# A change to a kernel

A Trainium2 kernel in Tile for eight cores. Each change is traced through the code before it is run; then its result is given, and at the end why.

## The inputs

From the reference program:

~~~python
D_MODEL = 1024
BATCH = 1
SEQ = 256
DEPTH = 1
DEC_BATCH = 1
DEC_SEQ = 1024
PAST_LEN = 256
GRID_W = 64
MIX_WIDTH = D_MODEL
CONV_WIDTH = MIX_WIDTH // 2
SSD_WIDTH = MIX_WIDTH - CONV_WIDTH
SSD_HEAD_DIM = 64
SSD_HEADS = SSD_WIDTH // SSD_HEAD_DIM
SSD_GROUPS = 2
HEADS_PER_GROUP = SSD_HEADS // SSD_GROUPS
D_STATE = 128
CHUNK = 128
KSIZE = 3
D_FF = 2816
N_MOD = 6
EPS = 1e-6
SSD_CONV_CH = SSD_WIDTH + 2 * SSD_GROUPS * D_STATE
D_IN_PROJ = 3 * CONV_WIDTH + 2 * SSD_WIDTH + 2 * SSD_GROUPS * D_STATE + 2 * SSD_HEADS
kernel_name = "hybrid_shortconv_ssd_convffn_diffusion_step"
_drawn_inputs = setup_float32
def setup_float32(seed: int = 0) -> dict:
    key = jax.random.key(0)
    ks = jax.random.split(key, 32)
    f32 = jnp.float32
    nrm = lambda k, shp, s: jax.random.normal(k, shp, f32) * s
    dt0 = jnp.exp(jax.random.uniform(ks[14], (DEPTH, 2, SSD_HEADS), f32, np.log(1e-3), np.log(1e-1)))
    return {
        "x_prompt": nrm(ks[0], (BATCH, SEQ, D_MODEL), 1.0),
        "x_sample": nrm(ks[1], (DEC_BATCH, DEC_SEQ, D_MODEL), 1.0),
        "state_ssd_fwd": nrm(ks[2], (DEC_BATCH, DEPTH, SSD_HEADS, SSD_HEAD_DIM, D_STATE), 0.5),
        "state_ssd_bwd": nrm(ks[3], (DEC_BATCH, DEPTH, SSD_HEADS, SSD_HEAD_DIM, D_STATE), 0.5),
        "c": nrm(ks[4], (DEC_BATCH, D_MODEL), 1.0),
        "c_ctx": nrm(ks[5], (D_MODEL,), 1.0),
        "g_norm1": 1.0 + nrm(ks[6], (DEPTH, D_MODEL), 0.02),
        "g_norm2": 1.0 + nrm(ks[7], (DEPTH, D_MODEL), 0.02),
        "w_ada": nrm(ks[8], (DEPTH, D_MODEL, N_MOD * D_MODEL), 0.5 * D_MODEL ** -0.5),
        "b_ada": nrm(ks[9], (DEPTH, N_MOD * D_MODEL), 0.02),
        "w_in": nrm(ks[10], (DEPTH, D_MODEL, D_IN_PROJ), D_MODEL ** -0.5),
        "w_conv_short": nrm(ks[11], (DEPTH, KSIZE, CONV_WIDTH), KSIZE ** -0.5),
        "w_conv_ssd": nrm(ks[12], (DEPTH, KSIZE, SSD_CONV_CH), KSIZE ** -0.5),
        "b_conv_ssd": nrm(ks[13], (DEPTH, SSD_CONV_CH), 0.02),
        "dt_bias": jnp.log(jnp.expm1(dt0)),
        "a_log": jnp.log(jax.random.uniform(ks[15], (DEPTH, 2, SSD_HEADS), f32, 1.0, 16.0)),
        "d_skip": 1.0 + nrm(ks[16], (DEPTH, SSD_HEADS), 0.1),
        "g_ssd_norm": 1.0 + nrm(ks[17], (DEPTH, SSD_WIDTH), 0.02),
        "w_out": nrm(ks[18], (DEPTH, MIX_WIDTH, D_MODEL), MIX_WIDTH ** -0.5),
        "w_up": nrm(ks[19], (DEPTH, D_MODEL, 2 * D_FF), D_MODEL ** -0.5),
        "w_ffn_conv": nrm(ks[20], (DEPTH, KSIZE, KSIZE, 2 * D_FF), KSIZE ** -1.0),
        "b_ffn_conv": nrm(ks[21], (DEPTH, 2 * D_FF), 0.02),
        "w_down": nrm(ks[22], (DEPTH, D_FF, D_MODEL), D_FF ** -0.5),
        "g_final": 1.0 + nrm(ks[23], (D_MODEL,), 0.02),
    }
def setup_float32(seed=0):
    import zlib
    import numpy as np
    out = dict(_drawn_inputs(seed))
    spreads = {}
    factors = {'g_norm2': 8.0, 'd_skip': 3.871, 'g_ssd_norm': 8.0, 'b_ffn_conv': 8.0, 'g_final': 2.9}
    for name, (base, spread) in spreads.items():
        noise = np.random.default_rng([zlib.crc32(name.encode()), seed]).standard_normal(out[name].shape)
        drawn = base * np.exp(spread * noise) if base else spread * noise
        out[name] = __import__('jax').numpy.asarray(drawn.astype(out[name].dtype))
    for name, factor in factors.items():
        out[name] = (out[name] * factor).astype(out[name].dtype)
    return out
def setup_inputs():
    return {k: jnp.asarray(v).astype(jnp.bfloat16) for k, v in setup_float32(0).items()}
~~~

## The kernel

This version passes the check below. Parts that the changes do not touch are left out, as marked.

~~~python
from contextlib import ExitStack
from concourse import mybir
import concourse.bass as bass
from concourse.masks import make_identity
from concourse.libnrt import PhysicalAddress
from concourse.replica_groups import get_dma_mask_from_physical, logical_to_physical_core_id
bf = mybir.dt.bfloat16
f32 = mybir.dt.float32
AF = mybir.ActivationFunctionType
OP = mybir.AluOpType
AX = mybir.AxisListType
ALL = ("core_a", "core_b", "hbm")
G = [list(range(8))]
# ... lines 14 to 28 left out
def kernel(tc, ins, outs):
    nc = tc.nc
    V, A, P, T, SP = nc.vector, nc.scalar, nc.gpsimd, nc.tensor, nc.sync
    pid = nc.partition_id()
    grp = pid // 4
    def dep(later, earlier):
        tc.add_manual_dep(later.ins, earlier.ins.name,
                          mybir.DependencyInfo(mybir.DependencyClass.Sync, mybir.DependencyReason.DATA), reason="")
    def bcast(dst, src, stream=None, **kw):
        with tc.collective(replica_groups=G, shared_outs=[dst], sems=1, stream=stream) as cc:
            (s,) = cc.sems
            inc = cc.remote_dma_broadcast_einops(dst, src, remote_sem=s, **kw)
            cc.wait_inc(s, inc, acquire=[dst])
    ET = mybir.EngineType
    with tc.manual_schedule(engines={ET.PE, ET.DVE, ET.Activation, ET.SP, ET.Pool}), \
            tc.sbuf_pool(name="sb", bufs=1) as pool, \
            tc.tile_pool(name="ps", bufs=8, space=bass.MemoryType.PSUM) as psp:
# ... lines 46 to 48 left out
        def sb(shape, dt, name):
            return pool.tile(shape, dt, name=name)
        def sc_(shape, dt, name):
            return pool2.tile(shape, dt, name=name)
        cnt = [0]
        def ps(shape, dt=f32):
            cnt[0] += 1
            return psp.tile(shape, dt, name=f"p{cnt[0]}", tag="ps")
        cl = sb([128, 2], bf, "cl")
        xs_t = sb([128, 1024], bf, "xs_t")
        xp_t = sc_([32, 1024], bf, "xp_t")
        A.dma_start(out=xp_t[:], in_=ins["x_prompt"][0])
        A.dma_start(out=xs_t[:], in_=ins["x_sample"][0])
        rowh = sb([16, 128], bf, "rowh")
        P.memset(rowh[:], 0.0)
        SP.dma_start(out=cl[:, 0:1], in_=ins["c"][0].unsqueeze(1))
        SP.dma_start(out=cl[:, 1:2], in_=ins["c_ctx"][:].unsqueeze(1))
        wada0 = sc_([128, 2048], bf, "wada0")
        SP.dma_start(out=wada0[:], in_=ins["w_ada"][0][:, 0:2048])
        rowg = sb([72, 128], bf, "rowg")
        SP.dma_start(out=rowg[0:48], in_=ins["b_ada"][0].rearrange("(t p) -> t p", p=128))
        SP.dma_start(out=rowg[48:56], in_=ins["g_norm1"][0].rearrange("(t p) -> t p", p=128))
# ... lines 71 to 77 left out
        SP.dma_start(out=wi[:, :, 384:400], in_=wiv[:, :, 3072:3088])
        SP.dma_start(out=rowg[56:64], in_=ins["g_norm2"][0].rearrange("(t p) -> t p", p=128))
        SP.dma_start(out=rowg[64:72], in_=ins["g_final"][:].rearrange("(t p) -> t p", p=128))
# ... lines 81 to 84 left out
        idn = sb([128, 128], bf, "idn")
# ... lines 86 to 89 left out
        SP.dma_start(out=rowh[0:3, 0:64].rearrange("t (w q) -> t w q", w=4), in_=bcv[:, :, bass.ds(pid, 1), :].rearrange("t w u q -> t w (u q)"))
        SP.dma_start(out=rowh[0:3, 64:128], in_=ins["w_conv_ssd"][0][:, bass.ds(pid * 64, 64)])
        bbv = ins["b_conv_ssd"][:, 512:1024].rearrange("t (w r q) -> t w r q", w=4, r=8)
        SP.dma_start(out=rowh[3:4, 0:64].rearrange("t (w q) -> t w q", w=4), in_=bbv[:, :, bass.ds(pid, 1), :].rearrange("t w u q -> t w (u q)"))
        SP.dma_start(out=rowh[3:4, 64:128], in_=ins["b_conv_ssd"][:, bass.ds(pid * 64, 64)])
        SP.dma_start(out=rowh[4:7, 64:128], in_=ins["w_conv_short"][0])
        SP.dma_start(out=rowh[7:15, 64:128], in_=ins["g_ssd_norm"][0].rearrange("(r q) -> r q", r=8))
        small = sb([128, 5], bf, "small")
        SP.dma_start(out=small[:, 0:2], in_=ins["dt_bias"][0].rearrange("a b -> (a b)").partition_broadcast(128))
        SP.dma_start(out=small[:, 2:4], in_=ins["a_log"][0].rearrange("a b -> (a b)").partition_broadcast(128))
        SP.dma_start(out=small[:, 4:5], in_=ins["d_skip"][0].partition_broadcast(128))
        st_t = sb([64, 2, 128], bf, "st_t")
        SP.dma_start(out=st_t[:, 0, :], in_=ins["state_ssd_fwd"][0, 0, 0])
        SP.dma_start(out=st_t[:, 1, :], in_=ins["state_ssd_bwd"][0, 0, 0])
# ... lines 104 to 109 left out
        junkS = sb([128, 1024], bf, "junkS")
        tS = sb([128, 1024], bf, "tS")
        sc = sb([128, 2], bf, "sc")
        A.activation(out=sc[:], in_=cl[:], func=AF.Silu)
        A.activation(out=junkS[:], in_=xs_t[:], func=AF.Square, accum_out=ss1[:, 0:1])
        V.scalar_tensor_tensor(out=tS[0:32], in0=xp_t[:], scalar=1.0, in1=xp_t[:], op0=OP.mult, op1=OP.mult, accum_out=ss1[0:32, 1:2])
        ms1 = sb([128, 2], f32, "ms1")
        rs1 = [sb([128, 1], f32, f"rs1{i}") for i in range(2)]
        V.tensor_scalar(out=ms1[0:32, 1:2], in0=ss1[0:32, 1:2], scalar1=1.0 / 1024, scalar2=EPS, op0=OP.mult, op1=OP.add)
        P.tensor_tensor(out=rs1[1][0:32], in0=ms1[0:32, 1:2], in1=mhalf[0:32], op=OP.pow)
        V.tensor_scalar(out=ms1[:, 0:1], in0=ss1[:, 0:1], scalar1=1.0 / 1024, scalar2=EPS, op0=OP.mult, op1=OP.add)
        P.tensor_tensor(out=rs1[0][:], in0=ms1[:, 0:1], in1=mhalf[:], op=OP.pow)
        xn_s = sc_([128, 1024], bf, "xn_s")
        xn_p = sc_([32, 1024], bf, "xn_p")
        V.tensor_scalar(out=xn_p[:], in0=xp_t[:], scalar1=rs1[1][0:32], scalar2=None, op0=OP.mult)
        V.tensor_scalar(out=xn_s[:], in0=xs_t[:], scalar1=rs1[0][:], scalar2=None, op0=OP.mult)
        hPr = sb([128, 8, 256], bf, "hPr")
        hSr = [sb([128, 8, 512], bf, f"hSr{i}") for i in range(2)]
# ... lines 128 to 131 left out
        g1, g2, gf = gall[:, 48:56], gall[:, 56:64], gall[:, 64:72]
        modall = sb([128, 48, 2], f32, "modall")
# ... lines 134 to 141 left out
        def ada_sum(part, t0, t1):
            n = t1 - t0
            V.tensor_reduce(out=modall[:, t0:t1, :].rearrange("p t c -> p (t c)"), in_=adag[part][:].rearrange("p r f -> p f r"), axis=AX.X, op=OP.add)
            V.tensor_tensor(out=modall[:, t0:t1, :], in0=modall[:, t0:t1, :], in1=bada[:, t0:t1].unsqueeze(2).to_broadcast([128, n, 2]), op=OP.add)
        with tc.collective(replica_groups=G, shared_outs=[hPr[:], adag[0][:], hSr[0][:], hSr[1][:]], sems=4, stream="c1") as cc:
            ada_mm(0, 0, 16, wada0)
            i1 = cc.remote_dma_broadcast_einops(adag[0][:], adap[0][:], remote_sem=cc.sems[1], repeat="R p f -> S p R f")
            pt = ps([128, 8, 32], bf)
# ... lines 150 to 152 left out
            i0 = cc.remote_dma_broadcast_einops(hPr[:], hoP[:].rearrange("p k t -> p (k t)"), remote_sem=cc.sems[0], repeat="R p f -> S p R f")
            pt = ps([128, 8, 128], bf)
# ... lines 155 to 158 left out
            i2 = cc.remote_dma_broadcast_einops(hSr[0][:], hoS[:, 0].rearrange("p k t -> p (k t)"), remote_sem=cc.sems[2], repeat="R p f -> S p R f")
            i3 = cc.remote_dma_broadcast_einops(hSr[1][:], hoS[:, 1].rearrange("p k t -> p (k t)"), remote_sem=cc.sems[3], repeat="R p f -> S p R f")
            idf = sb([16, 16], f32, "idf")
            make_identity(nc, idf[:])
            ones = sb([128, 128], bf, "ones")
            P.memset(ones[:], 1.0)
            tri = sb([128, 2, 128], bf, "tri")
            neg = sb([128, 2, 2, 128], bf, "neg")
# ... lines 167 to 173 left out
            rowb = sb([24, 128], bf, "rowb")
# ... lines 175 to 187 left out
            cc.wait_inc(cc.sems[0], i0, acquire=[hPr[:]])
            cc.wait_inc(cc.sems[1], i1, acquire=[adag[0][:]])
            cc.wait_inc(cc.sems[2], i2, acquire=[hSr[0][:]])
            cc.wait_inc(cc.sems[3], i3, acquire=[hSr[1][:]])
# ... lines 192 to 196 left out
        V.scalar_tensor_tensor(out=s1[:], in0=modall[:, 8:16, :], scalar=1.0, in1=g1.unsqueeze(2).to_broadcast([128, 8, 2]), op0=OP.add, op1=OP.mult)
# ... lines 198 to 213 left out
        for i, off in enumerate((0, 1536, 512, 1024)):
            d_ = load_wi(i + 1, off)
# ... lines 216 to 220 left out
        hall = sb([128, 16], f32, "hall")
# ... lines 222 to 224 left out
        dgd = sb([128, 64], bf, "dgd")
        def ffn_small_loads():
            for i in range(2):
                for dj in range(3):
                    for di in range(3):
                        SP.dma_start(out=roww[i * 33 + di * 11:i * 33 + di * 11 + 11, dj * 32:dj * 32 + 32],
                                     in_=ins["w_ffn_conv"][0][di, dj:dj + 1, bass.ds(pid * 352 + i * 2816, 352)].rearrange("u (t c) -> (u t) c", c=32))
# ... lines 232 to 247 left out
        wo = sc_([128, 8, 1024], bf, "wo")
        wu = sb([128, 8, 704], bf, "wu")
        hcb = sc_([128, 1280], bf, "hcb")
        zs = sc_([128, 1280], bf, "zs")
        gbb = sc_([64, 1280], bf, "gbb")
        def seg(t, i, lo=0, hi=128, off=0):
            return t[lo:hi, off:off + 1024].rearrange("p (r h t) -> p r h t", r=8, h=2)[:, :, i - 1, :]
        def proj(ct, i):
            pp = ps([128, 256 if i == 0 else 512])
            for k in range(8):
                rhs = hsc[:, k, 1024:1280] if i == 0 else hscv[:, k, :, i - 1, :]
                T.matmul(out=pp[:], lhsT=wi[:, k, ct * 128:(ct + 1) * 128], rhs=rhs, start=(k == 0), stop=(k == 7))
            return pp if i == 0 else pp[:].rearrange("p (r t) -> p r t", r=8)
# ... lines 261 to 274 left out
        csegs = [(preP, gcP, 0, 1024, 256), (preS, gcS, 0, 0, 512), (preS, gcS, 512, 512, 512)]
        bcseg = [(1024, 1280), (0, 1024)]
        qs = sb([128, 10, 2], f32, "qs")
        dah = sb([128, 2, 10, 2], bf, "dah")
        with tc.collective(replica_groups=G, shared_outs=[dtag[:], bcA[:], adag[1][:]], sems=4, stream="c2") as cc:
# ... lines 280 to 294 left out
            j0 = cc.remote_dma_broadcast_einops(dtag[:], dto[:], remote_sem=cc.sems[0], repeat="R p f -> S p R f")
            cc.wait_inc(cc.sems[0], j0, acquire=[dtag[:]])
# ... lines 297 to 303 left out
            d_ = SP.dma_start(out=wada1[:], in_=ins["w_ada"][0][:, 2048:6144])
            dep(d_, evp[0])
            xpj = sb([128, 256], bf, "xpj")
# ... lines 307 to 327 left out
            pb0 = proj(1, 0)
            for i, (pre, _, o, g0, n) in enumerate(csegs):
                pp = ps([128, n])
                for t in range(3):
                    T.matmul(out=pp[:], lhsT=dg_ssd[:, t, :], rhs=pre[:, o + t:o + t + n], start=(t == 0), stop=(t == 2))
                cva = A.activation(out=act[:, g0:g0 + n], in_=pp[:], func=AF.Silu, bias=hall[:, 3:4])
                if i == 0:
                    j1 = cc.remote_dma_broadcast_einops(bcA[:, :, 1024:1280], act[0:64, 1024:1280], remote_sem=cc.sems[1], repeat="R (w p) t -> S (R p) w t", sizes={"w": 4, "p": 16})
            j2 = cc.remote_dma_broadcast_einops(bcA[:, :, 0:1024], act[0:64, 0:1024], remote_sem=cc.sems[2], repeat="R (w p) t -> S (R p) w t", sizes={"w": 4, "p": 16})
            evac_b(0, pb0)
            evac_b(1, proj(1, 1))
            pcs = ps([128, 10, 2])
            for d in range(2):
                for i in range(2):
                    T.matmul(out=pcs[:, :, d], lhsT=tri[:, d, :], rhs=dah[:, i, :, d], start=(i == 0), stop=(i == 1))
            V.tensor_tensor(out=qs[:], in0=pcs[:], in1=lndt[:], op=OP.subtract)
            evac_b(2, proj(1, 2))
            ada_mm(1, 16, 48, wada1)
            j3 = cc.remote_dma_broadcast_einops(adag[1][:], adap[1][:], remote_sem=cc.sems[3], repeat="R p f -> S p R f")
            cc.wait_inc(cc.sems[1], j1, acquire=[bcA[:, :, 1024:1280]])
            cc.wait_inc(cc.sems[2], j2, acquire=[bcA[:, :, 0:1024]])
            cc.wait_inc(cc.sems[3], j3, acquire=[adag[1][:]])
        for lo, r0 in ((64, 512), (0, 0)):
            for rr_ in range(0, 8, 4):
                d_ = SP.dma_start(out=wo[lo:lo + 64, rr_:rr_ + 4], in_=ins["w_out"][0][r0 + rr_ * 64:r0 + rr_ * 64 + 256].rearrange("(r p) n -> p r n", r=4))
                dep(d_, cva)
        for t in range(3):
            V.tensor_scalar(out=dg_sh[64:128, t, :], in0=idn[64:128, 64:128], scalar1=hall[64:128, 4 + t:5 + t], scalar2=None, op0=OP.mult)
        V.tensor_scalar(out=dgd[64:128, :], in0=idn[64:128, 64:128], scalar1=smf[64:128, 4:5], scalar2=None, op0=OP.mult)
        def evac_c(i, pp):
            A.activation(out=dst(gbb, None, i, 0, 64), in_=pp[0:64], func=AF.Copy)
            V.tensor_tensor(out=dst(gcS, gcP, i, 64, 128, 1), in0=pp[64:128], in1=dst(hcb, None, i, 64, 128), op=OP.mult)
        E = sc_([128, 10, 2, 128], bf, "E")
        Dm = sc_([128, 10, 2, 128], bf, "Dm")
        Gm = sc_([128, 10, 128], bf, "Gm")
        cend = sb([128, 10, 2], f32, "cend")
        dmp = [hSr[0][:, 2 * i:2 * i + 2, :].rearrange("p a b -> p (a b)").bitcast(f32).rearrange("p (c d l) -> p c d l", c=2, d=2) for i in range(2)]
        xtok = sc_([128, 10, 64], bf, "xtok")
        xd = sc_([128, 10, 2, 64], bf, "xd")
        stF = sc_([128, 2, 10, 64], f32, "stF")
        stB = sc_([128, 2, 10, 64], bf, "stB")
        Btok = sc_([128, 10, 128], bf, "Btok")
        Mm = sc_([128, 10, 128], bf, "Mm")
        CE = E
        catP = sc_([128, 8, 32], bf, "catP")
        catS = wada0[:, 0:1024].rearrange("p (r t) -> p r t", r=8)
        catv = [catP[:], catS[:, 0:4], catS[:, 4:8]]
        groups = ((8, 10), (0, 4), (4, 8))
        prs = {}
        def csrow(c0):
            pr = ps([128, 2, 2, 128])
            for c in range(c0, c0 + 2):
                for d in range(2):
                    for i in range(2):
                        T.matmul(out=pr[:, c - c0, d, :], lhsT=dah[:, i, c, d:d + 1].to_broadcast([128, 128]), rhs=tri[:, d, :], start=(c == c0 and d == 0 and i == 0), stop=False, skip_group_check=True)
            A.activation(out=E[:, c0:c0 + 2], in_=pr[:], func=AF.Exp)
# ... lines 384 to 394 stand in the diff
        for c0 in (8, 0, 2, 4, 6):
            csrow(c0)
        evac_c(0, proj(2, 0))
        pt = ps([128, 10, 64], bf)
        for c in range(10):
            T.transpose(pt[:, c, :], act[64:128, c * 128:(c + 1) * 128], idn[64:128, 64:128])
        V.tensor_copy(xtok[:], pt[:])
        dec = sb([128, 10, 2], f32, "dec")
        dte = sb([128, 10, 2], f32, "dte")
        V.tensor_tensor(out=dte[:], in0=cend[:], in1=qs[:], op=OP.subtract)
        A.activation(out=dte[:], in_=dte[:], func=AF.Exp)
        A.activation(out=dec[:], in_=cend[:], func=AF.Exp)
        def btok(c0, c1):
            pt = ps([128, c1 - c0, 128], bf)
            for c in range(c0, c1):
                T.transpose(pt[:, c - c0, :], bdyn(grp, c * 128, (c + 1) * 128), idn[:])
            A.activation(out=Btok[:, c0:c1], in_=pt[:], func=AF.Copy)
# ... lines 412 to 425 stand in the diff
        def ce(c0, c1):
            P.tensor_tensor(out=CE[:, c0:c1], in0=E[:, c0:c1], in1=bdyn(grp + 2, c0 * 128, c1 * 128).rearrange("p (c l) -> p c l", l=128).unsqueeze(2).to_broadcast([128, c1 - c0, 2, 128]), op=OP.mult)
        def gmul(c0, c1):
            P.tensor_tensor(out=Gm[:, c0:c1], in0=Dm[:, c0:c1, 0, :], in1=Dm[:, c0:c1, 1, :], op=OP.add)
        pqs = {}
        def gmat(i):
            c0, c1 = groups[i]
            pqs[i] = ps([128, c1 - c0, 128])
            for c in range(c0, c1):
                T.matmul(out=pqs[i][:, c - c0, :], lhsT=bdyn(grp, c * 128, (c + 1) * 128), rhs=bdyn(grp + 2, c * 128, (c + 1) * 128), start=True, stop=True)
        def pmm(i):
            c0, c1 = groups[i]
            V.tensor_tensor(out=Mm[:, c0:c1], in0=pqs[i][:], in1=Gm[:, c0:c1], op=OP.mult)
        pcv = (preP[0:64, 0:256], preS[0:64, 0:512], preS[0:64, 512:1024])
        def pps(i):
            _, gcx, o, g0, n = csegs[i]
            pp = ps([64, n])
            for t in range(3):
                T.matmul(out=pp[:], lhsT=dg_sh[64:128, t, :], rhs=gcx[64:128, o + t:o + t + n], start=(t == 0), stop=(t == 2))
            A.activation(out=pcv[i], in_=pp[:], func=AF.Copy)
        adds = {}
        def addm(c0, c1):
            pq = ps([128, c1 - c0, 2, 64])
            for c in range(c0, c1):
                T.matmul(out=pq[:, c - c0].rearrange("p d q -> p (d q)"), lhsT=Btok[:, c, :], rhs=xd[:, c].rearrange("p d q -> p (d q)"), start=True, stop=True)
            adds.update({c: pq[:, c - c0] for c in range(c0, c1)})
        rcP = sc_([128, 8, 32], bf, "rcP")
        sq = sc_([128, 8, 32], bf, "sq")
        rcS = sc_([128, 8, 128], bf, "rcS")
        gm = modall[:, 16:24, :]
# ... lines 456 to 574 stand in the diff
            pg_ = ps([128, 256])
            for j in range(4):
                for k in range(2):
                    for l in range(2):
                        T.matmul(out=pg_[32 * j:32 * j + 32, k * 128:(k + 1) * 128], lhsT=gmh[:, l, i, j * 2 + k, 1:2].to_broadcast([128, 32]), rhs=idn[:], start=(l == 0), stop=(l == 1), tile_position=(0, 32 * j))
            ev = [(growP[i][:], pg_)]
            for h in range(2):
                pg_ = ps([128, 512])
                for k in range(4):
                    for l in range(2):
                        T.matmul(out=pg_[:, k * 128:(k + 1) * 128], lhsT=gmh[:, l, i, h * 4 + k, 0:1].to_broadcast([128, 128]), rhs=idn[:], start=(l == 0), stop=(l == 1))
                ev.append((growS[i][:, h * 512:(h + 1) * 512], pg_))
            return ev
        def gate_evac(ev):
            for o_, p_ in ev:
                A.activation(out=o_, in_=p_[:], func=AF.Copy)
        rr = sb([128, 4], f32, "rr")
        def rsq(dst_, src_, scale):
            V.tensor_scalar(out=dst_, in0=src_, scalar1=scale, scalar2=EPS, op0=OP.mult, op1=OP.add)
            return P.tensor_tensor(out=dst_, in0=dst_, in1=mhalf[0:dst_.shape[0]], op=OP.pow)
        x1P = sb([128, 256], bf, "x1P")
        x1S = sb([128, 1024], bf, "x1S")
        tP = sb([128, 256], bf, "tP")
        aS = sb([128, 1024], bf, "aS")
        ss2 = sb([128, 4], f32, "ss2")
        ss3 = sb([128, 3], f32, "ss3")
        def blocksum(col):
            pb = ps([128, 1])
            T.matmul(out=pb[:], lhsT=blkf[:], rhs=col, start=True, stop=True)
            return pb
# ... lines 605 to 610 stand in the diff
        def build_dgp(lo, hi):
            for m_ in range(lo, hi):
# ... lines 613 to 680 stand in the diff
        for g_ in range(3):
            A.activation(out=aS[:, hsl[g_]], in_=pO[g_][0][:], func=AF.Copy)
            A.activation(out=x1S[:, hsl[g_]], in_=pO[g_][1][:], func=AF.Copy, scale=rsd[:, 0:1])
        for g_ in range(3):
            V.tensor_tensor(out=tS[:, hsl[g_]], in0=x1S[:, hsl[g_]], in1=aS[:, hsl[g_]], op=OP.add)
            V.tensor_tensor(out=tS[:, hsl[g_]], in0=tS[:, hsl[g_]], in1=growS[0][:, hsl[g_]], op=OP.mult)
            V.tensor_tensor(out=x1S[:, hsl[g_]], in0=tS[:, hsl[g_]], in1=xs_t[:, hsl[g_]], op=OP.add)
            A.activation(out=junkS[:, hsl[g_]], in_=x1S[:, hsl[g_]], func=AF.Square, accum_out=ss3[:, g_:g_ + 1])
        V.tensor_reduce(out=ss2[:, 0:1], in_=ss3[:], axis=AX.X, op=OP.add)
        rsq(rr[:, 0:1], ss2[:, 0:1], 1.0 / 1024)
        scr.close()
        pool3 = scr2.enter_context(tc.sbuf_pool(name="sb3", bufs=1))
        def sb3(shape, dt, name):
            return pool3.tile(shape, dt, name=name)
        dgr = sb([128, 128], bf, "dgr")
        V.tensor_scalar(out=dgr[:], in0=idn[:], scalar1=rr[:, 0:1], scalar2=None, op0=OP.mult)
        def up_p(n):
            t, i = n // 2, n % 2
            m, col = MT[t], i * 352 + t * 128
            pp = ps([128, 256])
            for k in range(8):
                T.matmul(out=pp[0:m], lhsT=wu[:, k, col:col + m], rhs=hPv[:, k], start=(k == 0), stop=(k == 7))
            return A.activation(out=gridP[0:m, n, 1:257], in_=pp[0:m], func=AF.Copy)
        MT = (128, 128, 96)
        pw = ps([96, 66], bf)
        T.transpose(pw[:], roww[:], idn[0:66, 0:66])
        tapw = sb([96, 66], bf, "tapw")
        V.tensor_copy(tapw[:], pw[:])
        pt = ps([64, 2, 128], bf)
        for d in range(2):
            T.transpose(pt[:, d, :], fin[:, d, :], idn[:])
        finT = sb([64, 2, 128], bf, "finT")
        V.tensor_copy(finT[:], pt[:])
        up_p(0)
        up_p(1)
        pts = [ps([128, 8, 64]), ps([128, 4, 64]), ps([128, 4, 64])]
        for pt_, h, ks in ((pts[0], 0, range(8)), (pts[1], 1, range(4)), (pts[2], 1, range(4, 8))):
            for k in ks:
                T.matmul(out=pt_[:, k - ks[0], :], lhsT=x1S[:, k * 128:(k + 1) * 128], rhs=dgr[:, h * 64:h * 64 + 64], start=True, stop=True)
        def ev_s(h, k0_, k1_, pt_):
            n = k1_ - k0_
            V.tensor_tensor(out=ho2S[:, h, k0_:k1_], in0=pt_[:], in1=s2[:, k0_:k1_, 0:1].to_broadcast([128, n, 64]), op=OP.mult)
            V.tensor_tensor(out=ho2S[:, h, k0_:k1_], in0=ho2S[:, h, k0_:k1_], in1=b2[:, k0_:k1_, 0:1].to_broadcast([128, n, 64]), op=OP.add)
        ev_s(0, 0, 8, pts[0])
        for k in range(4):
            affine(A, ho2S[:, 1, k, :], pts[1][:, k, :], s2[:, k, 0:1], b2[:, k, 0:1])
        ev_s(1, 4, 8, pts[2])
        m1 = cc6.remote_dma_broadcast_einops(hSr[0][:], ho2S[:, 0].rearrange("p k t -> p (k t)"), remote_sem=cc6.sems[1], repeat="R p f -> S p R f")
        m2 = cc6.remote_dma_broadcast_einops(hSr[1][:], ho2S[:, 1].rearrange("p k t -> p (k t)"), remote_sem=cc6.sems[2], repeat="R p f -> S p R f")
        wst = sb([96, 2, 3, 11, 32], bf, "wst")
        P.tensor_tensor(out=wst[:].rearrange("p a b c d -> p (a b c) d"), in0=blk[0:96, 0:32].unsqueeze(1).to_broadcast([96, 66, 32]), in1=tapw[:].unsqueeze(2).to_broadcast([96, 66, 32]), op=OP.mult)
        cc6.wait_inc(cc6.sems[1], m1, acquire=[hSr[0][:]])
        cc6.wait_inc(cc6.sems[2], m2, acquire=[hSr[1][:]])
        cx6.close()
        wd = sb3([128, 8, 3, 1024], bf, "wd")
        wdv = ins["w_down"][0].rearrange("(r q) n -> r q n", r=8)
# ... lines 737 to 748 left out
        with tc.collective(replica_groups=G, shared_outs=[ractP[:], ractS[:], finA[:], yPA[:]], sems=6, stream="c7") as cc:
# ... lines 750 to 765 left out
            nf = cc.remote_dma_broadcast_einops(finA[:], finT[:].rearrange("p d n -> p (d n)"), remote_sem=cc.sems[4], repeat="R p f -> S p R f")
            cc.wait_inc(cc.sems[4], nf, acquire=[finA[:]])
            np_ = cc.remote_dma_broadcast_einops(ractP[:].rearrange("p r t f -> p r (t f)"), actP[:].rearrange("p r t f -> p r (t f)"), remote_sem=cc.sems[3], rearrange="R p S f -> S p R f")
            cc.wait_inc(cc.sems[3], np_, acquire=[ractP[:]])
# ... lines 770 to 793 left out
            def conv_s(n):
# ... lines 795 to 798 left out
                for h in range(2):
# ... lines 800 to 805 left out
                    g0 = h * 512
# ... lines 807 to 811 left out
                if i == 1:
                    ns = cc.remote_dma_broadcast_einops(ractS[0:m, t], actS[0:m, t], remote_sem=cc.sems[t], rearrange="R p S f -> S p R f")
                    cc.wait_inc(cc.sems[t], ns, acquire=[ractS[0:m, t]])
            for n in range(6):
                af = up_s(n)
                if n == 0:
                    for t_, nn in enumerate(MT):
                        for r in range(0, 8, 2):
                            d_ = SP.dma_start(out=wd[0:nn, r:r + 2, t_, :], in_=wdv[r:r + 2, t_ * 128:t_ * 128 + nn, :].rearrange("r q n -> q r n"))
# ... lines 821 to 846 left out
            pb = blocksum(ss2[:, 1:2])
            rsq(rr[:, 1:2], pb[:], 1.0 / 1024)
            V.scalar_tensor_tensor(out=yP[:], in0=x2P[:], scalar=rr[:, 1:2], in1=gfP[:], op0=OP.mult, op1=OP.mult)
            q0 = cc.remote_dma_broadcast_einops(yPA[:], yP[:], remote_sem=cc.sems[5], repeat="R p f -> S p R f")
            cc.wait_inc(cc.sems[5], q0, acquire=[yPA[:]])
# ... lines 852 to 858 left out
        for g_, (a, b) in enumerate(cg):
# ... lines 860 to 863 left out
        V.tensor_reduce(out=ss2[:, 0:1], in_=ss3[:], axis=AX.X, op=OP.add)
        rsq(rr[:, 0:1], ss2[:, 0:1], 1.0 / 1024)
        V.tensor_tensor(out=x2S[:], in0=x2S[:], in1=gfS[:], op=OP.mult)
# ... lines 867 to 869 left out
        with tc.collective(replica_groups=G, shared_outs=[hSr[0][:], hSr[1][:]], sems=4, stream="c8") as cc:
            cc.wait_entry_barrier(synchronizes=[hSr[0][:], hSr[1][:]])
            for arm in tc.SwitchCoreId([ET.Pool], n=128):
                rank = arm.logical % 8
                peers = [PhysicalAddress.from_phys(logical_to_physical_core_id(arm.logical - rank + r, arm.node_id_4), node_id=arm.pa.node_id) for r in range(8)]
                if rank:
                    root = peers[0]
                    for c in range(4):
                        cc.remote_dma(yC[c][:, rank], yS[:, ysl[c]], remote_sem=cc.sems[c], pid=root.pnc, routing_id=root.rid,
                                      dma_engine_mask=get_dma_mask_from_physical(arm.pa.phys, root.phys))
                else:
                    tot = sum(bin(get_dma_mask_from_physical(q.phys, arm.pa.phys)).count("1") for q in peers[1:])
                    for c in range(4):
                        cc.wait_inc(cc.sems[c], tot, acquire=[yC[c]])
        SP.dma_start(out=outs[1][0][0:128, :], in_=yS[:])
# ... lines 885 to 887 left out
~~~

## The check

Each version is built for the chip and then run in the instruction-level simulator with its race detector on. The run must end, and the outputs must be finite and agree with the reference within bounds. A version can fail by a data race, a semaphore race, a deadlock, NaN or inf, wrong values, a read of memory that it has not written, or a refusal by the build. The simulator fills memory that was never written with NaN and refuses most reads of bytes that still belong to an earlier tile. Tile gives a tile its slot at its first write; tiles of one tag take their slots in the order in which the code first writes them, while other ready work may be reordered; a deadlock over slots is found when the kernel is built.

## Change 1, to the kernel above

~~~diff
--- before.py
+++ after.py
@@ -384,11 +384,11 @@
             V.tensor_copy(cend[:, c0:c0 + 2, 0], pr[:, :, 0, 127])
             V.tensor_copy(cend[:, c0:c0 + 2, 1], pr[:, :, 1, 0])
             prs[c0] = pr
+        def mask_pe(c0):
+            T.matmul(out=prs[c0][:].rearrange("p a b c -> p (a b c)"), lhsT=idn[:], rhs=neg[:].rearrange("p a b c -> p (a b c)"), start=False, stop=True, skip_group_check=True)
         def mask(c0):
-            pr = prs[c0]
-            T.matmul(out=pr[:].rearrange("p a b c -> p (a b c)"), lhsT=idn[:], rhs=neg[:].rearrange("p a b c -> p (a b c)"), start=False, stop=True, skip_group_check=True)
             dtmp = dmp[c0 // 2 % 2]
-            V.tensor_tensor(out=dtmp, in0=pr[:], in1=qs[:, c0:c0 + 2, :].unsqueeze(3).to_broadcast([128, 2, 2, 128]), op=OP.subtract)
+            V.tensor_tensor(out=dtmp, in0=prs[c0][:], in1=qs[:, c0:c0 + 2, :].unsqueeze(3).to_broadcast([128, 2, 2, 128]), op=OP.subtract)
             A.activation(out=Dm[:, c0:c0 + 2], in_=dtmp, func=AF.Exp)
         def bdyn(w, a_, b_):
             return bcA[:, bass.ds(w, 1), a_:b_].rearrange("p u t -> p (u t)")
@@ -412,14 +412,6 @@
         def xdm(c0, c1):
             n = c1 - c0
             V.tensor_tensor(out=xd[:, c0:c1], in0=xtok[:, c0:c1].unsqueeze(2).to_broadcast([128, n, 2, 64]), in1=dte[:, c0:c1].unsqueeze(3).to_broadcast([128, n, 2, 64]), op=OP.mult)
-        def fold_g(r, e):
-            g_, w_ = hall[64:128, 7 + r:8 + r], wo[64:128, r, :]
-            if e is A:
-                A.activation(out=w_, in_=w_, func=AF.Copy, scale=g_)
-            elif e is V:
-                V.tensor_scalar(out=w_, in0=w_, scalar1=g_, scalar2=None, op0=OP.mult)
-            else:
-                P.tensor_tensor(out=w_, in0=w_, in1=g_.to_broadcast([64, 1024]), op=OP.mult)
         def warm(t_, n, cnt_):
             for _ in range(cnt_):
                 T.matmul(out=t_, lhsT=idn[:, 0:t_.shape[0]], rhs=ones[:, 0:1].to_broadcast([128, n]), start=True, stop=True)
@@ -456,119 +448,6 @@
         b2 = modall[:, 24:32, :]
         fin = sb([128, 2, 64], bf, "fin")
         fint = sb([128, 2, 64], f32, "fint")
-        with tc.collective(replica_groups=G, shared_outs=[rcP[:], rcS[:]], sems=2, stream="c4") as cc:
-            def cat_a(i):
-                _, _, _, g0, n = csegs[i]
-                td = catv[i].shape[2]
-                P.tensor_tensor(out=catv[i][0:64], in0=pcv[i].rearrange("p (r t) -> p r t", t=td), in1=gbb[:, g0:g0 + n].rearrange("p (r t) -> p r t", t=td), op=OP.mult)
-            def ymm(i, w=0):
-                _, gcx, o, g0, n = csegs[i]
-                c0, c1 = groups[i]
-                pq = ps([128, c1 - c0, 128])
-                warm(pq[:, 0:2].rearrange("p c l -> p (c l)"), 256, w)
-                T.matmul(out=pq[64:128].rearrange("p c l -> p (c l)"), lhsT=dgd[64:128, :], rhs=act[64:128, g0:g0 + n], start=True, stop=False, skip_group_check=True)
-                for c in range(c0, c1):
-                    mm = [(xtok[:, c, :], Mm[:, c, :])]
-                    if c != 8:
-                        mm.append((stB[:, 0, c, :], CE[:, c, 0, :]))
-                    if c != 9:
-                        mm.append((stB[:, 1, c, :], CE[:, c, 1, :]))
-                    for j, (l, r) in enumerate(mm):
-                        T.matmul(out=pq[64:128, c - c0, :], lhsT=l, rhs=r, start=False, stop=(j == len(mm) - 1), skip_group_check=True)
-                return pq
-            def cat_y(i, pq):
-                _, gcx, o, g0, n = csegs[i]
-                td = catv[i].shape[2]
-                return V.tensor_tensor(out=catv[i][64:128], in0=pq[64:128].rearrange("p c l -> p (c l)").rearrange("p (r t) -> p r t", t=td), in1=zs[64:128, g0:g0 + n].rearrange("p (r t) -> p r t", t=td), op=OP.mult)
-            ce(8, 10)
-            mask(8)
-            xdm(8, 10)
-            btok(8, 10)
-            gmul(8, 10)
-            ce(0, 4)
-            ce(4, 8)
-            gmat(0)
-            addm(8, 10)
-            xdm(0, 4)
-            mask(0)
-            pmm(0)
-            A.activation(out=stB[:, 0, 9, :], in_=adds[8][:, 0, :], func=AF.Copy)
-            A.activation(out=stB[:, 1, 8, :], in_=adds[9][:, 1, :], func=AF.Copy)
-            pps(0)
-            btok(0, 4)
-            y0 = ymm(0)
-            mask(2)
-            xdm(4, 8)
-            yo = cat_y(0, y0)
-            cat_a(0)
-            k0 = cc.remote_dma_broadcast_einops(rcP[:], catP[:], remote_sem=cc.sems[0], rearrange="R p S f -> S p R f")
-            wuv = ins["w_up"][0].rearrange("(k p) n -> p k n", p=128)
-            for i in range(2):
-                for k in range(0, 8, 4):
-                    d_ = SP.dma_start(out=wu[:, k:k + 4, i * 352:i * 352 + 352], in_=wuv[:, k:k + 4, bass.ds(pid * 352 + i * 2816, 352)])
-                    dep(d_, yo)
-            ffn_small_loads()
-            btok(4, 8)
-            pc1 = proj(2, 1)
-            mask(4)
-            mask(6)
-            pt = ps([128, 2, 64], bf)
-            for d in range(2):
-                T.transpose(pt[:, d, :], st_t[:, d, :], idn[0:64, 0:64])
-            V.tensor_copy(stF[:, 0, 0, :], pt[:, 0, :])
-            V.tensor_copy(stF[:, 1, 7, :], pt[:, 1, :])
-            A.activation(out=fint[:, 0, :], in_=adds[8][:, 0, :], func=AF.Copy, scale=dec[:, 9, 0:1])
-            A.activation(out=fint[:, 1, :], in_=adds[9][:, 1, :], func=AF.Copy, scale=dec[:, 8, 1:2])
-            V.tensor_tensor(out=fin[:, 0, :], in0=adds[9][:, 0, :], in1=fint[:, 0, :], op=OP.add)
-            V.tensor_tensor(out=fin[:, 1, :], in0=adds[8][:, 1, :], in1=fint[:, 1, :], op=OP.add)
-            addm(0, 4)
-            addm(4, 8)
-            evac_c(1, pc1)
-            pc2 = proj(2, 2)
-            fold_g(0, P)
-            gmul(0, 8)
-            fold_g(1, P)
-            def rec(i):
-                for d, c, nx in ((0, i, i + 1), (1, 7 - i, 6 - i)):
-                    V.scalar_tensor_tensor(out=stF[:, d, nx, :], in0=stF[:, d, c, :], scalar=dec[:, c, d:d + 1], in1=adds[c][:, d, :], op0=OP.mult, op1=OP.add)
-            rec(0)
-            rec(1)
-            evac_c(2, pc2)
-            pps(1)
-            gmat(1)
-            for i in range(2, 7):
-                rec(i)
-                if i == 2:
-                    A.activation(out=stB[:, 0, 0:4, :], in_=stF[:, 0, 0:4, :], func=AF.Copy)
-                    A.activation(out=stB[:, 1, 4:8, :], in_=stF[:, 1, 4:8, :], func=AF.Copy)
-            pps(2)
-            gmat(2)
-            A.activation(out=stB[:, 0, 4:8, :], in_=stF[:, 0, 4:8, :], func=AF.Copy)
-            A.activation(out=stB[:, 1, 0:4, :], in_=stF[:, 1, 0:4, :], func=AF.Copy)
-            cat_a(1)
-            cat_a(2)
-            pmm(1)
-            pmm(2)
-            for r in range(2, 6):
-                fold_g(r, A)
-            y1 = ymm(1, 4)
-            ada_sum(1, 16, 48)
-            cat_y(1, y1)
-            y2 = ymm(2)
-            cat_y(2, y2)
-            k1 = cc.remote_dma_broadcast_einops(rcS[:], catS, remote_sem=cc.sems[1], rearrange="R p S f -> S p R f")
-            s2 = sb([128, 8, 2], f32, "s2")
-            gt = modall[:, 40:48, :]
-            gmh = sb([128, 2, 2, 8, 2], bf, "gmh")
-            for i, g_ in enumerate((gm, gt)):
-                V.tensor_copy(gmh[:, 0, i], g_)
-                V.tensor_tensor(out=gmh[:, 1, i], in0=g_, in1=gmh[:, 0, i], op=OP.subtract)
-            V.scalar_tensor_tensor(out=s2[:], in0=modall[:, 32:40, :], scalar=1.0, in1=g2.unsqueeze(2).to_broadcast([128, 8, 2]), op0=OP.add, op1=OP.mult)
-            cc.wait_inc(cc.sems[0], k0, acquire=[rcP[:]])
-            V.tensor_tensor(out=sq[64:128, :, 0:32], in0=rcP[64:128], in1=rcP[64:128], op=OP.mult)
-            fold_g(6, V)
-            fold_g(7, V)
-            cc.wait_inc(cc.sems[1], k1, acquire=[rcS[:]])
         growS = [sb([128, 1024], bf, f"growS{i}") for i in range(2)]
         growP = [sb([128, 256], bf, f"growP{i}") for i in range(2)]
         def gate_rows(i):
@@ -605,6 +484,8 @@
         ho2P = sb([128, 8, 32], bf, "ho2P")
         ho2S = sb([128, 2, 8, 64], bf, "ho2S")
         sqs = sc_([128, 8, 128], bf, "sqs")
+        gP = sc_([128, 8, 32], bf, "gP")
+        gS = Mm[:, 0:8]
         rsd = sb([128, 2], f32, "rsd")
         aP = sc_([128, 256], bf, "aP")
         dgp = sb([128, 18, 128], bf, "dgp")
@@ -613,68 +494,175 @@
                 n_, j = m_ // 3, m_ % 3
                 t, i = n_ // 2, n_ % 2
                 P.tensor_tensor(out=dgp[:, m_, :], in0=idn[:], in1=tapb[:, i * 12 + j * 3 + t:i * 12 + j * 3 + t + 1].to_broadcast([128, 128]), op=OP.mult)
-        pw = ps([128, 24], bf)
-        T.transpose(pw[:], rowb[:], idn[0:24, 0:24])
-        tapb = sb([128, 24], f32, "tapb")
-        V.tensor_copy(tapb[:], pw[:])
-        pss = ps([128, 1])
-        pA = ps([128, 256])
-        pY = ps([128, 256])
-        for j in range(4):
-            for r_ in range(8):
-                T.matmul(out=pss[32 * j:32 * j + 32], lhsT=sq[64:128, r_, 0:32], rhs=ones[64:128, 0:1], start=(r_ == 0), stop=(r_ == 7), tile_position=(64, 32 * j))
-        rsq(rsd[:, 1:2], pss[:], 1.0 / 512)
-        build_dgp(0, 6)
-        def outp_p(rs, n0):
-            for n_, r in enumerate(rs):
+        with tc.collective(replica_groups=G, shared_outs=[rcP[:], rcS[:]], sems=2, stream="c4") as cc:
+            def cat_a(i):
+                _, _, _, g0, n = csegs[i]
+                td = catv[i].shape[2]
+                P.tensor_tensor(out=catv[i][0:64], in0=pcv[i].rearrange("p (r t) -> p r t", t=td), in1=gbb[:, g0:g0 + n].rearrange("p (r t) -> p r t", t=td), op=OP.mult)
+            def ymm(i, w=0):
+                _, gcx, o, g0, n = csegs[i]
+                c0, c1 = groups[i]
+                pq = ps([128, c1 - c0, 128])
+                warm(pq[:, 0:2].rearrange("p c l -> p (c l)"), 256, w)
+                T.matmul(out=pq[64:128].rearrange("p c l -> p (c l)"), lhsT=dgd[64:128, :], rhs=act[64:128, g0:g0 + n], start=True, stop=False, skip_group_check=True)
+                for c in range(c0, c1):
+                    mm = [(xtok[:, c, :], Mm[:, c, :])]
+                    if c != 8:
+                        mm.append((stB[:, 0, c, :], CE[:, c, 0, :]))
+                    if c != 9:
+                        mm.append((stB[:, 1, c, :], CE[:, c, 1, :]))
+                    for j, (l, r) in enumerate(mm):
+                        T.matmul(out=pq[64:128, c - c0, :], lhsT=l, rhs=r, start=False, stop=(j == len(mm) - 1), skip_group_check=True)
+                return pq
+            def cat_y(i, pq):
+                _, gcx, o, g0, n = csegs[i]
+                td = catv[i].shape[2]
+                return V.tensor_tensor(out=catv[i][64:128], in0=pq[64:128].rearrange("p c l -> p (c l)").rearrange("p (r t) -> p r t", t=td), in1=zs[64:128, g0:g0 + n].rearrange("p (r t) -> p r t", t=td), op=OP.mult)
+            ce(8, 10)
+            for c0 in (8, 0, 2, 4, 6):
+                mask_pe(c0)
+            mask(8)
+            xdm(8, 10)
+            btok(8, 10)
+            gmat(0)
+            btok(0, 4)
+            gmul(8, 10)
+            ce(0, 4)
+            mask(0)
+            xdm(0, 4)
+            pc1 = proj(2, 1)
+            btok(4, 8)
+            addm(8, 10)
+            mask(2)
+            pmm(0)
+            A.activation(out=stB[:, 0, 9, :], in_=adds[8][:, 0, :], func=AF.Copy)
+            A.activation(out=stB[:, 1, 8, :], in_=adds[9][:, 1, :], func=AF.Copy)
+            pps(0)
+            y0 = ymm(0)
+            cat_a(0)
+            xdm(4, 8)
+            mask(4)
+            yo = cat_y(0, y0)
+            k0 = cc.remote_dma_broadcast_einops(rcP[:], catP[:], remote_sem=cc.sems[0], rearrange="R p S f -> S p R f")
+            ce(4, 8)
+            wuv = ins["w_up"][0].rearrange("(k p) n -> p k n", p=128)
+            for i in range(2):
+                for k in range(0, 8, 4):
+                    d_ = SP.dma_start(out=wu[:, k:k + 4, i * 352:i * 352 + 352], in_=wuv[:, k:k + 4, bass.ds(pid * 352 + i * 2816, 352)])
+                    dep(d_, yo)
+            ffn_small_loads()
+            mask(6)
+            addm(0, 4)
+            pt = ps([128, 2, 64], bf)
+            for d in range(2):
+                T.transpose(pt[:, d, :], st_t[:, d, :], idn[0:64, 0:64])
+            addm(4, 8)
+            pc2 = proj(2, 2)
+            gmul(0, 8)
+            V.tensor_copy(stF[:, 0, 0, :], pt[:, 0, :])
+            V.tensor_copy(stF[:, 1, 7, :], pt[:, 1, :])
+            evac_c(1, pc1)
+            A.activation(out=fint[:, 0, :], in_=adds[8][:, 0, :], func=AF.Copy, scale=dec[:, 9, 0:1])
+            A.activation(out=fint[:, 1, :], in_=adds[9][:, 1, :], func=AF.Copy, scale=dec[:, 8, 1:2])
+            def rec(i):
+                for d, c, nx in ((0, i, i + 1), (1, 7 - i, 6 - i)):
+                    V.scalar_tensor_tensor(out=stF[:, d, nx, :], in0=stF[:, d, c, :], scalar=dec[:, c, d:d + 1], in1=adds[c][:, d, :], op0=OP.mult, op1=OP.add)
+            rec(0)
+            rec(1)
+            V.tensor_tensor(out=fin[:, 0, :], in0=adds[9][:, 0, :], in1=fint[:, 0, :], op=OP.add)
+            V.tensor_tensor(out=fin[:, 1, :], in0=adds[8][:, 1, :], in1=fint[:, 1, :], op=OP.add)
+            evac_c(2, pc2)
+            pps(1)
+            gmat(1)
+            for i in range(2, 7):
+                rec(i)
+                if i == 2:
+                    A.activation(out=stB[:, 0, 0:4, :], in_=stF[:, 0, 0:4, :], func=AF.Copy)
+                    A.activation(out=stB[:, 1, 4:8, :], in_=stF[:, 1, 4:8, :], func=AF.Copy)
+                if i == 4:
+                    cc.wait_inc(cc.sems[0], k0, acquire=[rcP[:]])
+                    gq = hall[64:128, 7:15].unsqueeze(2)
+                    V.tensor_tensor(out=sq[64:128], in0=rcP[64:128], in1=rcP[64:128], op=OP.mult)
+                    V.tensor_tensor(out=gP[64:128], in0=rcP[64:128], in1=gq.to_broadcast([64, 8, 32]), op=OP.mult)
+            pps(2)
+            gmat(2)
+            A.activation(out=stB[:, 0, 4:8, :], in_=stF[:, 0, 4:8, :], func=AF.Copy)
+            A.activation(out=stB[:, 1, 0:4, :], in_=stF[:, 1, 0:4, :], func=AF.Copy)
+            cat_a(1)
+            cat_a(2)
+            pss = ps([128, 1])
+            pA = ps([128, 256])
+            pY = ps([128, 256])
+            for j in range(4):
+                for r_ in range(8):
+                    T.matmul(out=pss[32 * j:32 * j + 32], lhsT=sq[64:128, r_, 0:32], rhs=ones[64:128, 0:1], start=(r_ == 0), stop=(r_ == 7), tile_position=(64, 32 * j))
+            for r in range(8):
                 for j in range(4):
-                    T.matmul(out=pA[32 * j:32 * j + 32, :], lhsT=rcP[0:64, r, :], rhs=wo[0:64, r, j * 256:(j + 1) * 256], start=(n_ + n0 == 0), stop=(n_ + n0 == 7), tile_position=(0, 32 * j))
-                    T.matmul(out=pY[32 * j:32 * j + 32, :], lhsT=rcP[64:128, r, :], rhs=wo[64:128, r, j * 256:(j + 1) * 256], start=(n_ + n0 == 0), stop=(n_ + n0 == 7), tile_position=(64, 32 * j))
-        outp_p((0, 1, 2, 3), 0)
-        ev0 = gate_rows(0)
-        outp_p((4, 6, 7, 5), 4)
-        gate_evac(ev0[0:1])
-        A.activation(out=aP[:], in_=pA[:], func=AF.Copy)
-        gate_evac(ev0[1:])
-        V.scalar_tensor_tensor(out=tP[:], in0=pY[:], scalar=rsd[:, 1:2], in1=aP[:], op0=OP.mult, op1=OP.add)
-        V.tensor_tensor(out=tP[:], in0=tP[:], in1=growP[0][:], op=OP.mult)
-        V.tensor_tensor(out=x1P[:], in0=tP[:], in1=xpj[:], op=OP.add)
-        V.scalar_tensor_tensor(out=junkS[:, 0:256], in0=x1P[:], scalar=1.0, in1=x1P[:], op0=OP.mult, op1=OP.mult, accum_out=ss2[:, 1:2])
-        ev1 = gate_rows(1)
-        gate_evac(ev1)
-        A.activation(out=sc[:], in_=cl[:], func=AF.Silu)
-        pb = blocksum(ss2[:, 1:2])
-        rsq(rr[:, 1:2], pb[:], 1.0 / 1024)
+                    T.matmul(out=pA[32 * j:32 * j + 32, :], lhsT=rcP[0:64, r, :], rhs=wo[0:64, r, j * 256:(j + 1) * 256], start=(r == 0), stop=(r == 7), tile_position=(0, 32 * j))
+                    T.matmul(out=pY[32 * j:32 * j + 32, :], lhsT=gP[64:128, r, :], rhs=wo[64:128, r, j * 256:(j + 1) * 256], start=(r == 0), stop=(r == 7), tile_position=(64, 32 * j))
+            pmm(1)
+            y1 = ymm(1)
+            pmm(2)
+            A.activation(out=aP[:], in_=pA[:], func=AF.Copy)
+            rsq(rsd[:, 1:2], pss[:], 1.0 / 512)
+            ada_sum(1, 16, 48)
+            cat_y(1, y1)
+            y2 = ymm(2)
+            V.scalar_tensor_tensor(out=tP[:], in0=pY[:], scalar=rsd[:, 1:2], in1=aP[:], op0=OP.mult, op1=OP.add)
+            gt = modall[:, 40:48, :]
+            gmh = sb([128, 2, 2, 8, 2], bf, "gmh")
+            for i, g_ in enumerate((gm, gt)):
+                V.tensor_copy(gmh[:, 0, i], g_)
+                V.tensor_tensor(out=gmh[:, 1, i], in0=g_, in1=gmh[:, 0, i], op=OP.subtract)
+            cat_y(2, y2)
+            k1 = cc.remote_dma_broadcast_einops(rcS[:], catS, remote_sem=cc.sems[1], rearrange="R p S f -> S p R f")
+            s2 = sb([128, 8, 2], f32, "s2")
+            V.scalar_tensor_tensor(out=s2[:], in0=modall[:, 32:40, :], scalar=1.0, in1=g2.unsqueeze(2).to_broadcast([128, 8, 2]), op0=OP.add, op1=OP.mult)
+            pw = ps([128, 24], bf)
+            T.transpose(pw[:], rowb[:], idn[0:24, 0:24])
+            ev0 = gate_rows(0)
+            gate_evac(ev0)
+            V.tensor_tensor(out=tP[:], in0=tP[:], in1=growP[0][:], op=OP.mult)
+            V.tensor_tensor(out=x1P[:], in0=tP[:], in1=xpj[:], op=OP.add)
+            V.scalar_tensor_tensor(out=junkS[:, 0:256], in0=x1P[:], scalar=1.0, in1=x1P[:], op0=OP.mult, op1=OP.mult, accum_out=ss2[:, 1:2])
+            tapb = sb([128, 24], f32, "tapb")
+            V.tensor_copy(tapb[:], pw[:])
+            ev1 = gate_rows(1)
+            gate_evac(ev1)
+            A.activation(out=sc[:], in_=cl[:], func=AF.Silu)
+            pb = blocksum(ss2[:, 1:2])
+            rsq(rr[:, 1:2], pb[:], 1.0 / 1024)
+            V.tensor_scalar(out=tP[:], in0=x1P[:], scalar1=rr[:, 1:2], scalar2=None, op0=OP.mult)
+            pt = ps([128, 2, 128], bf)
+            for i in range(2):
+                T.transpose(pt[:, i, :], tP[:, i * 128:(i + 1) * 128], idn[:])
+            hj = ho2P[:].rearrange("p (j i) t -> p i j t", i=2)
+            sj, bj = [m_[:, :, 1].rearrange("p (j i) -> p i j", i=2) for m_ in (s2, b2)]
+            for i in range(2):
+                V.tensor_tensor(out=hj[:, i], in0=pt[:, i, :].rearrange("p (j t) -> p j t", t=32), in1=sj[:, i].unsqueeze(2).to_broadcast([128, 4, 32]), op=OP.mult)
+            V.tensor_tensor(out=ho2P[:], in0=ho2P[:], in1=b2[:, :, 1:2].to_broadcast([128, 8, 32]), op=OP.add)
+            cc.wait_inc(cc.sems[1], k1, acquire=[rcS[:]])
+        for h in range(2):
+            V.tensor_tensor(out=gS[64:128, 4 * h:4 * h + 4], in0=rcS[64:128, 4 * h:4 * h + 4], in1=hall[64:128, 7 + 4 * h:11 + 4 * h].unsqueeze(2).to_broadcast([64, 4, 128]), op=OP.mult)
+        cx6 = ExitStack()
+        cc6 = cx6.enter_context(tc.collective(replica_groups=G, shared_outs=[hPr[:], hSr[0][:], hSr[1][:]], sems=3, stream="c6"))
+        m0 = cc6.remote_dma_broadcast_einops(hPr[:], ho2P[:].rearrange("p k t -> p (k t)"), remote_sem=cc6.sems[0], repeat="R p f -> S p R f")
         V.tensor_tensor(out=sqs[64:128], in0=rcS[64:128], in1=rcS[64:128], op=OP.mult)
-        V.tensor_scalar(out=tP[:], in0=x1P[:], scalar1=rr[:, 1:2], scalar2=None, op0=OP.mult)
+        cc6.wait_inc(cc6.sems[0], m0, acquire=[hPr[:]])
         cg = ((0, 512), (512, 896), (896, 1024))
         pO = {}
         def outp(g_, r0=0, r1=8):
             if r0 == 0:
                 pO[g_] = [ps([128, cg[g_][1] - cg[g_][0]]) for i in range(2)]
             for r in range(r0, r1):
-                for i in range(2):
-                    T.matmul(out=pO[g_][i][:], lhsT=rcS[64 * i:64 * i + 64, r, :], rhs=wo[64 * i:64 * i + 64, r, cg[g_][0]:cg[g_][1]], start=(r == 0), stop=(r == 7))
-        outp(0, 0, 5)
-        pt = ps([128, 2, 128], bf)
-        for i in range(2):
-            T.transpose(pt[:, i, :], tP[:, i * 128:(i + 1) * 128], idn[:])
-        hj = ho2P[:].rearrange("p (j i) t -> p i j t", i=2)
-        sj, bj = [m_[:, :, 1].rearrange("p (j i) -> p i j", i=2) for m_ in (s2, b2)]
-        for i in range(2):
-            V.tensor_tensor(out=hj[:, i], in0=pt[:, i, :].rearrange("p (j t) -> p j t", t=32), in1=sj[:, i].unsqueeze(2).to_broadcast([128, 4, 32]), op=OP.mult)
-        V.tensor_tensor(out=ho2P[:], in0=ho2P[:], in1=b2[:, :, 1:2].to_broadcast([128, 8, 32]), op=OP.add)
-        build_dgp(6, 10)
-        cx6 = ExitStack()
-        cc6 = cx6.enter_context(tc.collective(replica_groups=G, shared_outs=[hPr[:], hSr[0][:], hSr[1][:]], sems=3, stream="c6"))
-        m0 = cc6.remote_dma_broadcast_einops(hPr[:], ho2P[:].rearrange("p k t -> p (k t)"), remote_sem=cc6.sems[0], repeat="R p f -> S p R f")
-        cc6.wait_inc(cc6.sems[0], m0, acquire=[hPr[:]])
-        outp(0, 5, 8)
+                for i, rc in enumerate((rcS, gS)):
+                    T.matmul(out=pO[g_][i][:], lhsT=rc[64 * i:64 * i + 64, r, :], rhs=wo[64 * i:64 * i + 64, r, cg[g_][0]:cg[g_][1]], start=(r == 0), stop=(r == 7))
+        outp(0)
         pss2 = ps([128, 1])
         for r in range(8):
             T.matmul(out=pss2[:], lhsT=sqs[64:128, r, :], rhs=ones[64:128, 0:1], start=(r == 0), stop=(r == 7))
         rsq(rsd[:, 0:1], pss2[:], 1.0 / 512)
-        build_dgp(10, 18)
+        build_dgp(0, 18)
         outp(1)
         outp(2)
         hsl = [slice(*c_) for c_ in cg]
~~~

### Trace

1. Hunks in order.
   - Hunk 1 splits `mask` into `mask_pe` (a PE add of `neg` into `prs[c0]`) and `mask` (V subtract, A exp).
   - Hunk 2 drops `fold_g`, so `wo` is no longer scaled in place.
   - Hunk 3 removes the c4 block here.
   - Hunk 4 adds `gP` (8·32·2 = 512 B per partition) and `gS = Mm[:, 0:8]`.
   - Hunk 5 puts c4 back, reordered. The prompt's norm, projection, gates and `ho2P` are now inside it; `k0` is waited after `rec(4)`, `k1` at the end. `gP` and `gS` replace the scaled weights, c6 follows at once, and `build_dgp(0, 18)` runs late. The PSUM tag "ps" (8 slots) is used in a new order.

2. Does the split lose the mask or touch `cend`? `csrow` reads `pr` for `E` (A) and `cend` (V). `mask_pe` then writes with `start=False`, and `mask` subtracts `qs`. In every `pr`, the first matmul alone carries `start`: it clears the bank's bits, later columns overwrite, and `i == 1` adds. The mask matmul therefore adds onto set bits, as the Trainium skill's PSUM page states for a matmul without `first_mm`. No other tile shares a live bank. The write after the reads of `pr` is a tracked dependency, and `mask_pe` covers 8, 0, 2, 4, 6, exactly the keys that `mask` uses. Values hold.

3. The `dmp` ring: `c0 // 2 % 2` gives 0, 0, 1, 0, 1 for 8, 0, 2, 4, 6. `mask(0)` on V waits for the exp of 8 on A, `mask(4)` for that of 0, and `mask(6)` for that of 2. On A the order is exp8, B8 evacuation, B0, exp0, B4, exp2, two `stB` copies, S0, exp4, exp6. None of these needs a later V or PE instruction that waits back on it.

4. Slots, the main question. Five `prs`, the `proj(2, 0)` tile and the `xtok` tile make 7.
   - `btok(8,10)` is the 8th. `gmat(0)` takes the slot freed by `evac_c(0)`, and `btok(0,4)` the one freed by the `xtok` copy.
   - At `pc1` the live set is prs×5, B8, G0, B0. The release comes from `mask(8)` or the B8 copy, neither needing later PE work.
   - `btok(4,8)`: prs 0, 2, 4, 6, G0, B0, pc1, plus B4 = 8. `addm(8, 10)` takes the slot of B0 or prs0.
   - `pps(0)`: prs 2, 4, 6, G0, pc1, B4, A8, S0 = 8. `ymm(0)` takes that of B4 or prs2; `mask(2)` precedes `pmm(0)` on V.

5. Would a strict rotation of slots deadlock here? The tenth-odd tile, A8, would then wait for prs6, released by `mask(6)` after `cat_y(0, y0)`, while `y0` follows A8 on PE. But the earlier code under rotation would also hang: its `btok(0, 4)` would wait for prs4, released by `mask(4)` after `cat_y(0, y0)`, with `y0` behind `btok(0, 4)`. That version passes, so slots come from whichever is free, and the cycle does not arise.

6. The remaining slots.
   - After `cat_y(0)`: prs4 is gone and prs6 about to go. Even holding both, pc1, A8, A0, PT, A4, the count is 7 and `pc2` is the 8th.
   - `pps(1)` and `gmat(1)` follow the release of prs6 by `mask(6)`: pc1, A8, A0, PT, A4, pc2, S1, G1 = 8. `pps(2)` and `gmat(2)` take those of PT, pc1, S1 or A8, freed by the `stF` copies, `evac_c(1)`, the S1 copy and `fin`.
   - Then A0, A4, G1, S2, G2 and `pss`, `pA`, `pY` make 8. `ymm(1)` takes A0's or S2's slot, after the `rec` loop or the copy. `ymm(2)`: G2 and G1 go at `pmm`.
   - `pw`, three tiles of `ev0`, three of `ev1`, `pb` and `pt` find `pss`, `pA`, `pY`, Y1 and Y2 read by V and A before they need them; `tapb` frees `pw`.
   - `outp(0..2)` hold 6 and `pss2` makes 7. No cycle.

7. Can the wait for `k0` hang? `k0` is sent after `cat_a(0)` and `cat_y(0, y0)`, which need `pps(0)`, `pmm(0)`, `stB` 8 and 9, and CE 8 and 9; all stand earlier. The wait comes later, after `rec(4)`, on every core. The send does not depend on anything behind that wait. `k1` likewise precedes its wait. Each send has its own `cc.sems[...]`, so no wait can be met by the other's increments.

8. `gP`: who writes it before `pY` reads it? `V.tensor_tensor(out=gP[64:128], ...)` covers 64 partitions × 8 × 32, after the acquire of `rcP`. `gq` is `hall[64:128, 7:15]`, the columns `fold_g` used as `7 + r`, so rank r gets its own scale. Both SBUF inputs start at partition 64, so the two-quadrant hang on the Trainium skill's VectorE page does not apply. The rms still comes from unscaled `sq`, and `rsd` is applied on `pY` alone. Scaling the activation rather than the weight is algebraically equal, with one bf16 rounding either way.

9. `gS` lies over `Mm`, which `ymm(1)` and `ymm(2)` read through c = 7. The write comes after `cat_y(2, y2)`, `k1` and its wait; the same tile is tracked, so V waits for PE. h = 0 covers r 0–3 with hall 7–10, h = 1 covers r 4–7 with 11–14. `outp` reads only `gS[64:128, r, :]`, all written. It also reads `rcS[0:64]` and the unscaled `wo`, loaded whole by the two `lo` loops.

10. Moved reads. `gmh` follows `ada_sum(1, 16, 48)`, as does `s2`. `ev0` follows `gmh`, and `tapb` is written before `build_dgp(0, 18)`. `evac_c(2)` still precedes `pps(1)`, which reads columns that it writes. `gmul(0, 8)` follows all masks, and `pmm(1)` follows it. `ce(4, 8)` precedes `ymm(1)`. `rec(2)` writes index 3 forward and 4 backward, just what the first `stB` copies read.

11. PE tiling: `pA` uses row tile 0, `pY` and `pss` row tile 64, in different PSUM tiles, hence different banks. `start` at r = 0 clears per quadrant, and each j owns one quadrant. `ymm(1)` with `w=0` writes only `pq[64:128]`, and only that half is read.

12. c6 opens after c4 closes. `hSr[0]` last served `dmp`, read before `gmul(0, 8)`, and it is in c6's `shared_outs`. `m0` reads a finished `ho2P`. Space grows by 512 B; the total cannot be formed from the printed lines.

13. Weighing: no certain fault was met. The riskiest new access is `gS` over `Mm`, closed by the tracked write after `ymm(2)`. The residual risks are the 512 B and a slot cycle missed in step 6. A pass is forecast.

Verdict before the run: it passes the check (chance of passing: 84 in 100).

### Result

The version passed the check.

## Why change 1 passed

A near version produced NaN or inf:

~~~text
concourse.bass_interp.WorkerFailure: Worker process crashed during simulation: 8 (exit code 1)
Worker 8 raised bass_rust.NonfiniteError: dt.float32@hSr0_196_set:[[2048, 128], [1, 512]]_acted has 9592 nonfinite elements, 14.63623046875%
~~~

From that version to this one:

~~~diff
--- before.py
+++ after.py
@@ -520,8 +520,8 @@
                 return V.tensor_tensor(out=catv[i][64:128], in0=pq[64:128].rearrange("p c l -> p (c l)").rearrange("p (r t) -> p r t", t=td), in1=zs[64:128, g0:g0 + n].rearrange("p (r t) -> p r t", t=td), op=OP.mult)
             ce(8, 10)
+            for c0 in (8, 0, 2, 4, 6):
+                mask_pe(c0)
             mask(8)
             xdm(8, 10)
-            for c0 in (8, 0, 2, 4, 6):
-                mask_pe(c0)
             btok(8, 10)
             gmat(0)
~~~

The riskiest place is the new split of the mask step. `mask(8)` subtracts `qs` from `prs[8]` and exponentiates into `Dm`. That gives the decay factors only if `neg` has already been added to `prs[8]` on the PE.

The passing version emits `for c0 in (8, 0, 2, 4, 6): mask_pe(c0)` before `mask(8)`, so the V read in `mask` depends on the PE write. The near version emits `mask(8)` first. Tile tracks dependencies in the order of the code, so V then reads the unmasked sums and `mask_pe(8)` merely follows that read.

The near version's message reports 9592 nonfinite elements at an `_acted` access over `hSr0`, as float32, 512 per partition. `dmp` is that view: `hSr[0]` bitcast to f32, shape 2·2·128 = 512. In the printed code only `mask` uses that view, in the V subtract into `dtmp` and the exp `A.activation(out=Dm[:, c0:c0 + 2], in_=dtmp, func=AF.Exp)`. Without `neg`, entries on the wrong side of the triangle reach the exp with large positive arguments and overflow. The share of 14.6 % fits a part of the masked entries.

The deciding rule, program order as dependency, comes from the code and Tile's tracking. Slots, semaphores and the `gP` and `gS` reads also hold, as the run shows.

On a chip. No chip run of this version is shown, and a pass in the simulator leaves that open.

The trace in hindsight. The forecast was right, but step 2, which should decide the case, closes only the accumulation onto set bits, the reads of `pr` before the mask and the key set. It does not say that the `mask_pe` loop stands before `mask(8)`, the order on which the near version fails.

Step 13 names "`gS` over `Mm`" as the riskiest access; the near version breaks at `prs[8]`.

Step 11's "only `pq[64:128]`, and only that half is read" matches `ymm` and `cat_y`. Step 3's ring values 0, 0, 1, 0, 1 recount correctly, as do step 4's first counts.

Step 5 infers free-slot allocation from the earlier version passing; the run agrees with no deadlock. Its "tenth-odd tile" is a miscount: A8 is the thirteenth tile counted from `prs[8]`, which is why a rotation over 8 slots would give it the slot of prs6, the fifth. Step 12 left the space total open, and the build settles it.

To carry over. When a helper that both adds on the PE and reads on another engine is split in two, check that every call of the adding half stands in the code before the reading half for the same tile, since Tile orders accesses as written.
